# Reordering the seven-product projections: product and weight-preparation order, staged preparation in the look-ahead line, and the grouping of the FFN down projection

A Trainium2 kernel in Tile, reviewed for correctness before it was run.

## The reference

~~~python
import jax, jax.numpy as jnp
from jax import lax
import numpy as np
D_MODEL = 1024
BATCH = 1
SEQ = 512
DEPTH = 2
N_A = DEPTH // 2
N_B = DEPTH - N_A
N_HEADS = 16
HEAD_DIM = D_MODEL // N_HEADS
CONV_W = 3
D_FF = 2816
Q_BLOCK = 128
EPS = 1e-6
kernel_name = "yoco_shortconv_fox_hybrid"
def rmsnorm(x, g):
    xf = x.astype(jnp.float32)
    y = xf * lax.rsqrt(jnp.mean(xf * xf, axis=-1, keepdims=True) + EPS)
    return (y * g).astype(x.dtype)
def causal_dwconv(u, w):
    width = w.shape[0]
    s = u.shape[1]
    up = jnp.pad(u, ((0, 0), (width - 1, 0), (0, 0)))
    return sum(up[:, i:i + s] * w[i] for i in range(width))
def short_conv_mixer(xn, w_in, conv_w, w_out):
    proj = xn @ w_in
    b, c, h = jnp.split(proj, 3, axis=-1)
    u = causal_dwconv(c * h, conv_w)
    return (b * u) @ w_out
def conv_ffn(xn, w_up, conv_w, w_down):
    up = xn @ w_up
    a, g = jnp.split(up, 2, axis=-1)
    a = causal_dwconv(a, conv_w)
    return (jax.nn.silu(a) * g) @ w_down
def forgetting_attention(q, k, v, c):
    bsz, nh, s_len, hd = q.shape
    nb = s_len // Q_BLOCK
    scale = hd ** -0.5
    qb = q.reshape(bsz, nh, nb, Q_BLOCK, hd).transpose(2, 0, 1, 3, 4)
    cb = c.reshape(bsz, nh, nb, Q_BLOCK).transpose(2, 0, 1, 3)
    kpos = jnp.arange(s_len)
    def one_block(args):
        q_i, c_i, i = args
        s = jnp.einsum('bhqd,bhkd->bhqk', q_i, k, preferred_element_type=jnp.float32) * scale
        s = s + c_i[..., None] - c[:, :, None, :]
        qpos = i * Q_BLOCK + jnp.arange(Q_BLOCK)
        s = jnp.where(kpos[None, :] <= qpos[:, None], s, -jnp.inf)
        p = jax.nn.softmax(s, axis=-1)
        return jnp.einsum('bhqk,bhkd->bhqd', p.astype(v.dtype), v)
    o = lax.map(one_block, (qb, cb, jnp.arange(nb)))
    return o.transpose(1, 0, 3, 2, 4).reshape(bsz, s_len, nh * hd)
def setup_inputs(seed: int = 0) -> dict:
    key = jax.random.key(seed)
    ks = jax.random.split(key, 17)
    f32 = jnp.float32
    out_scale = (2 * DEPTH) ** -0.5
    def nrm(k, shape, scale):
        return jax.random.normal(k, shape, f32) * scale
    def gain(k, shape):
        return 1.0 + 0.02 * jax.random.normal(k, shape, f32)
    x = nrm(ks[0], (BATCH, SEQ, D_MODEL), 1.0)
    attn_norm = gain(ks[1], (DEPTH, D_MODEL))
    ffn_norm = gain(ks[2], (DEPTH, D_MODEL))
    a_w_in = nrm(ks[3], (N_A, D_MODEL, 3 * D_MODEL), D_MODEL ** -0.5)
    a_conv = nrm(ks[4], (N_A, CONV_W, D_MODEL), CONV_W ** -0.5)
    a_w_out = nrm(ks[5], (N_A, D_MODEL, D_MODEL), out_scale * D_MODEL ** -0.5)
    kv_norm = gain(ks[6], (D_MODEL,))
    w_kvf = jnp.concatenate([
        nrm(ks[7], (D_MODEL, 2 * D_MODEL), D_MODEL ** -0.5),
        nrm(ks[8], (D_MODEL, N_HEADS), 0.1 * D_MODEL ** -0.5),
    ], axis=1)
    b_f = jax.random.uniform(ks[9], (N_HEADS,), f32, 1.0, 6.0)
    k_norm = gain(ks[10], (HEAD_DIM,))
    b_w_qg = nrm(ks[11], (N_B, D_MODEL, 2 * D_MODEL), D_MODEL ** -0.5)
    q_norm = gain(ks[12], (N_B, HEAD_DIM))
    b_w_out = nrm(ks[13], (N_B, D_MODEL, D_MODEL), out_scale * D_MODEL ** -0.5)
    ffn_w_up = nrm(ks[14], (DEPTH, D_MODEL, 2 * D_FF), D_MODEL ** -0.5)
    ffn_conv = nrm(ks[15], (DEPTH, CONV_W, D_FF), CONV_W ** -0.5)
    ffn_w_down = nrm(ks[16], (DEPTH, D_FF, D_MODEL), out_scale * D_FF ** -0.5)
    return {"x": x, "attn_norm": attn_norm, "ffn_norm": ffn_norm,
            "a_w_in": a_w_in, "a_conv": a_conv, "a_w_out": a_w_out,
            "kv_norm": kv_norm, "w_kvf": w_kvf, "b_f": b_f, "k_norm": k_norm,
            "b_w_qg": b_w_qg, "q_norm": q_norm, "b_w_out": b_w_out,
            "ffn_w_up": ffn_w_up, "ffn_conv": ffn_conv, "ffn_w_down": ffn_w_down}
def reference(x, attn_norm, ffn_norm, a_w_in, a_conv, a_w_out, kv_norm, w_kvf, b_f,
              k_norm, b_w_qg, q_norm, b_w_out, ffn_w_up, ffn_conv, ffn_w_down):
    bsz, s_len, d = x.shape
    k = v = c = None
    for l in range(DEPTH):
        if l < N_A:
            xn = rmsnorm(x, attn_norm[l])
            x = x + short_conv_mixer(xn, a_w_in[l], a_conv[l], a_w_out[l])
        else:
            if l == N_A:
                h = rmsnorm(x, kv_norm)
                kvf = h @ w_kvf
                k_s = kvf[..., :d].reshape(bsz, s_len, N_HEADS, HEAD_DIM)
                v_s = kvf[..., d:2 * d].reshape(bsz, s_len, N_HEADS, HEAD_DIM)
                f_logit = (kvf[..., 2 * d:] + b_f).astype(jnp.float32)
                k = rmsnorm(k_s, k_norm).transpose(0, 2, 1, 3)
                v = v_s.transpose(0, 2, 1, 3)
                c = jnp.cumsum(jax.nn.log_sigmoid(f_logit), axis=1).transpose(0, 2, 1)
            j = l - N_A
            xn = rmsnorm(x, attn_norm[l])
            qg = xn @ b_w_qg[j]
            q = rmsnorm(qg[..., :d].reshape(bsz, s_len, N_HEADS, HEAD_DIM), q_norm[j])
            q = q.transpose(0, 2, 1, 3)
            o = forgetting_attention(q, k, v, c)
            o = o * jax.nn.sigmoid(qg[..., d:])
            x = x + o @ b_w_out[j]
        xn = rmsnorm(x, ffn_norm[l])
        x = x + conv_ffn(xn, ffn_w_up[l], ffn_conv[l], ffn_w_down[l])
    return x
_drawn_inputs = setup_inputs
def setup_inputs(seed=0):
    import zlib
    import numpy as np
    out = dict(_drawn_inputs(seed))
    spreads = {}
    factors = {'attn_norm': 3.323,
     'ffn_norm': 5.113,
     'kv_norm': 25.968,
     'k_norm': 24.21,
     'q_norm': 29.185}
    for name, (base, spread) in spreads.items():
        noise = np.random.default_rng([zlib.crc32(name.encode()), seed]).standard_normal(out[name].shape)
        drawn = base * np.exp(spread * noise) if base else spread * noise
        out[name] = __import__('jax').numpy.asarray(drawn.astype(out[name].dtype))
    for name, factor in factors.items():
        out[name] = (out[name] * factor).astype(out[name].dtype)
    return out
~~~

## The kernel before

This version passed the check below.

Parts that the change does not touch are left out, as marked.

~~~python
from contextlib import ExitStack, contextmanager
import concourse.bass as bass
import concourse.tile as tile
from concourse import mybir
from concourse._compat import with_exitstack
F32 = mybir.dt.float32
F32R = mybir.dt.float32r
BF16 = mybir.dt.bfloat16
AF = mybir.ActivationFunctionType
ALU = mybir.AluOpType
PSUM = bass.MemoryType.PSUM
DRAM = bass.MemoryType.DRAM
P = 128
T = 512
D = 1024
KT = D // P
HT = T // 2
H = 16
NP = H // 2
HD = 64
DFF = 2816
JT = DFF // P
NB = T // P
EPS = 1e-6
PG = {"mix": 0, "ffn0": 8, "kv": 16, "attn": 24, "ffn1": 32}
PC_A = 40
PC_F = (64, 64 + 66)
PC_QN = 196
PC_KN = 197
PC_BF = 198
NPAR = 208
C_ID = 0
C_MASK = 128
C_E = 256
C_ET = 384
NCST = 384 + 1024
@with_exitstack
def trunk(ctx: ExitStack, tc: tile.TileContext, x_t, a_in, a_out, up0, down0, wk, wv, wf, wqg, b_out,
          up1, down1, par, cst, out_t):
    nc = tc.nc
    const = ctx.enter_context(tc.tile_pool(name="const", bufs=1))
    misc = ctx.enter_context(tc.tile_pool(name="misc", bufs=8))
    small = ctx.enter_context(tc.tile_pool(name="small", bufs=3))
    normed_ = ctx.enter_context(tc.tile_pool(name="norm", bufs=16))
    banks = {n: ctx.enter_context(tc.tile_pool(name=n, bufs=b, space=PSUM))
             for n, b in (("mm", 2), ("st", 4), ("at", 2))}
    dram = ctx.enter_context(tc.tile_pool(name="dram", bufs=1, space=DRAM))
    pool = {}
    def stage(*sizes):
        pools = ExitStack()
        pool.clear()
        for name, bufs in sizes:
            pool[name] = pools.enter_context(tc.tile_pool(name=name, bufs=bufs))
        return pools
    count = [0]
    def new(pool, tag, shape, dtype, **kw):
        count[0] += 1
        return pool.tile(shape, dtype, tag=tag, name=f"{tag}_{count[0]}", **kw)
# ... lines 59 to 66 left out
    def R():
        return new(pool["raw"], "raw", [P, 2 * T], F32)
    def S():
        return new(pool["sum"], "sum", [P, 2 * T], F32)
# ... lines 71 to 76 left out
    pr = const.tile([P, NPAR], F32, tag="pr", name="pr")
    cs = const.tile([P, C_ET], F32, tag="cs", name="cs")
    dense = (("raw", 4), ("sum", 4), ("g", 32), ("w", 12))
    pools = stage(*dense)
    x = [G() for _ in range(KT)]
    ones = const.tile([P, P], F32R, tag="ones", name="ones")
    nc.vector.memset(ones.bitcast(F32), 1.0)
    busy = G(F32R)
    nc.vector.memset(busy.bitcast(F32), 0.0)
    idle = bank("at")
    one1 = const.tile([P, 16], F32, tag="one1", name="one1")
    nc.vector.memset(one1, 1.0)
    ident = cs[:, C_ID:C_ID + P]
    def parts(raw, n):
        step = 2 * T if "w" in pool else T
        for c0 in range(0, n, step):
            c1 = min(n, c0 + step)
            if step > T:
                hi, lo = W(F32R), W(F32R)
            else:
                hi, lo = new(pool["whi"], "whi", [P, T], F32R), new(pool["wlo"], "wlo", [P, T], F32R)
            w = c1 - c0
            nc.scalar.copy(out=hi[:, :w], in_=raw[:, c0:c1])
            nc.vector.tensor_tensor(out=lo[:, :w], in0=raw[:, c0:c1], in1=hi[:, :w].bitcast(F32), op=ALU.subtract)
            yield from ((hi[:, c:c + P], lo[:, c:c + P]) for c in range(0, w, P))
    def weights(src):
        raw = R()
        nc.sync.dma_start(out=raw, in_=src)
        yield from parts(raw, D)
    def mac(ps, lh, rh, first, last):
        for h in range(2):
            f = slice(h * T // 2, (h + 1) * T // 2)
            go, end = first and h == 0, last and h == 1
            nc.tensor.matmul(ps[:, f], lhsT=lh[0], rhs=rh[0][:, f], start=go, stop=False, skip_group_check=True)
            nc.tensor.matmul(ps[:, f], lhsT=lh[0], rhs=rh[1][:, f], start=False, stop=False, skip_group_check=True)
            nc.tensor.matmul(ps[:, f], lhsT=lh[1], rhs=rh[0][:, f], start=False, stop=end, skip_group_check=True)
    class Line:
        def __init__(self, ahead, loads):
            self.units, self.loaded, self.ready = [], 0, 0
            self.cap, self.rawcap = ahead, loads
            self.pending = []
        def add(self, unit):
            unit.line, unit.at = self, len(self.units)
            self.units.append(unit)
            return unit
        def load_to(self, n):
            while self.loaded < min(n, len(self.units)):
                self.units[self.loaded].load()
                self.loaded += 1
        def use(self, unit):
            need, k = 0, unit.at
            while k < len(self.units):
                need += self.units[k].size
                if need > self.cap and k > unit.at:
                    break
                k += 1
            self.load_to(k)
            while self.ready < k:
                self.pending.append(self.units[self.ready].prepare())
                next(self.pending[-1], None)
                self.ready += 1
            if unit.at + 1 == self.ready:
                self.mid()
            need, n = 0, self.ready
            while n < len(self.units):
                need += self.units[n].raws
                if need > self.rawcap:
                    break
                n += 1
            self.load_to(n)
        def mid(self):
            for p in self.pending:
                for _ in p:
                    pass
            self.pending = []
    class One:
        size, raws = 2, 1
        def __init__(self, src):
            self.src = src
        def load(self):
            self.raw = R()
            nc.sync.dma_start(out=self.raw, in_=self.src)
        def prepare(self):
            self.w = list(parts(self.raw, D))
            yield
    def gemm(unit, xs):
        unit.line.use(unit)
        unit.line.mid()
        ps = mmps()
        for k, w in enumerate(unit.w):
            mac(ps, w, xs[k], k == 0, k == KT - 1)
        return ps
    def gemm2(units, xs, hold=1):
        for unit in units:
            unit.line.use(unit)
            unit.line.mid()
        pss = [mmps() for _ in units]
        for ks in (range(KT - hold), range(KT - hold, KT)):
            for unit, ps in zip(units, pss):
                for k in ks:
                    mac(ps, unit.w[k], xs[k], k == 0, k == KT - 1)
        return pss
    def split(src, hi=None, lo=None, eng=None):
        hi = hi if hi is not None else G(F32R)
        lo = lo if lo is not None else G(F32R)
        nc.scalar.copy(out=hi, in_=src)
        (eng or nc.vector).tensor_tensor(out=lo, in0=src, in1=hi.bitcast(F32), op=ALU.subtract)
        return hi, lo
    def scaled_split(src, gain, at=None):
        hi, lo = at or (G(F32R), G(F32R))
        chain["split"] = nc.scalar.activation(out=hi, in_=src, func=AF.Copy, scale=gain)
        chain["low"] = nc.vector.scalar_tensor_tensor(out=lo, in0=src, scalar=gain, in1=hi.bitcast(F32),
# ... lines 189 to 191 left out
    def ordered(ins, to):
        if to is not None:
            tc.add_manual_dep(ins.ins, to.ins.name,
# ... lines 195 to 198 left out
    def in_order(*engines):
# ... lines 200 to 202 left out
        for eng in engines:
            own = [i for i in list(traced)[n:] if i.engine == eng.engine]
            for a, b in zip(own[:-1], own[1:]):
                tc.add_manual_dep(b, a.name, mybir.DependencyInfo(mybir.DependencyClass.NoSync,
# ... lines 207 to 221 left out
    class Norm:
# ... lines 223 to 232 left out
        def square(self, k, eng=None):
            sq = M()
            nc.scalar.activation(out=sq, in_=x[k], func=AF.Square)
            if self.acc is not None:
                (eng or nc.gpsimd).tensor_tensor(out=sq, in0=sq, in1=self.acc, op=ALU.add)
            self.acc = sq
        def finish(self):
            ps = bank("at")
            hi, lo = split(self.acc, M(F32R), M(F32R))
            nc.tensor.matmul(ps, lhsT=ones, rhs=hi, start=True, stop=False)
            nc.tensor.matmul(ps, lhsT=ones, rhs=lo, start=False, stop=True)
            v = new(const, "v1", [P, T], F32, bufs=1)
            r = new(const, "r", [P, T], F32, bufs=1)
# ... lines 246 to 260 left out
            nc.scalar.copy(out=blocks(hi), in_=src)
            nc.vector.tensor_tensor(out=blocks(lo), in0=src, in1=blocks(hi).bitcast(F32), op=ALU.subtract)
            for h, n in enumerate(names):
                ops[n] = hi[:, h * HT:(h + 1) * HT], lo[:, h * HT:(h + 1) * HT]
        g = G(F32R)
        nc.scalar.copy(out=g[:, 0:HT], in_=v[:, 2])
        nc.vector.tensor_tensor(out=g[:, HT:T], in0=v[:, 2], in1=g[:, 0:HT].bitcast(F32), op=ALU.subtract)
        ops["2"] = g[:, 0:HT], g[:, HT:T]
        return ops
    class Seven:
        size, raws = 7, 2
        def __init__(self, src, n):
            self.n, self.src = n, src
            self.b = n * P
        def load(self):
            b = self.b
            self.raw = R(), R()
            for h, r in enumerate(self.raw):
                nc.sync.dma_start(out=r[:, 0:2 * b], in_=self.src[:, 2 * h * b:2 * (h + 1) * b])
        def prepare(self):
            b, (r0, r1) = self.b, self.raw
            s, s2 = S(), S()
            nc.gpsimd.tensor_tensor(out=blocks(s[:, 0:2 * b], b), in0=blocks(r0[:, 0:2 * b], b),
                                    in1=blocks(r1[:, b:2 * b], b).to_broadcast([P, 2, b]), op=ALU.add)
            nc.gpsimd.tensor_tensor(out=s2[:, 0:b], in0=s[:, 0:b], in1=r0[:, b:2 * b], op=ALU.add)
            nc.gpsimd.tensor_tensor(out=s2[:, b:2 * b], in0=s2[:, 0:b], in1=r1[:, 0:b], op=ALU.add)
            self.w = {}
            for names, raw in (("75", s), ("14", r0), ("63", s2), ("2", r1)):
                n = len(names) * b
                hi = W(F32R)
                lo = hi[:, n:2 * n] if len(names) == 1 else W(F32R)
                nc.scalar.copy(out=hi[:, 0:n], in_=raw[:, 0:n])
                nc.vector.tensor_tensor(out=lo[:, 0:n], in0=raw[:, 0:n], in1=hi[:, 0:n].bitcast(F32), op=ALU.subtract)
                for h, m in enumerate(names):
                    self.w[m] = hi[:, h * b:(h + 1) * b], lo[:, h * b:(h + 1) * b]
                if names == "14":
                    yield
        def go(self, names, xs, ks):
            l, r = slice(0, HT), slice(HT, T)
            for m in names:
                ps = {"1": self.b0[:, l], "2": self.b0[:, l], "5": self.b0[:, r], "3": self.b0[:, r],
                      "7": self.b1[:, l], "4": self.b1[:, l], "6": self.b1[:, r]}[m]
                for p in ks:
                    c = slice(p * P, (p + 1) * P)
                    wh, wl = (z[:, c] for z in self.w[m])
                    xh, xl = xs[p][m]
                    nc.tensor.matmul(ps, lhsT=wh, rhs=xh, start=m in "57" and p == 0, stop=False, skip_group_check=True)
                    nc.tensor.matmul(ps, lhsT=wh, rhs=xl, start=False, stop=False, skip_group_check=True)
                    nc.tensor.matmul(ps, lhsT=wl, rhs=xh, start=False, stop=p == self.n - 1, skip_group_check=True)
        def begin(self):
            self.b0, self.b1 = mmps(), mmps()
            self.s = M()
            self.v = M()
        def early(self, names, xs, ks):
            last = self.n - 1 in ks
            for m in names:
                self.go(m, xs, ks)
                if last and m == "5":
                    nc.scalar.copy(out=self.s[:, 0:HT], in_=self.b0[:, HT:T])
                if last and m == "7":
                    nc.scalar.copy(out=self.s[:, HT:T], in_=self.b1[:, 0:HT])
                if last and m == "1":
                    nc.scalar.copy(out=self.v[:, HT:T], in_=self.b0[:, 0:HT])
        def sums(self):
            nc.gpsimd.tensor_tensor(out=self.s[:, 0:HT], in0=self.s[:, 0:HT], in1=self.s[:, HT:T], op=ALU.add)
            nc.vector.tensor_tensor(out=self.v[:, 0:HT], in0=self.v[:, HT:T], in1=self.b1[:, HT:T], op=ALU.subtract)
            nc.gpsimd.tensor_tensor(out=self.v[:, HT:T], in0=self.s[:, 0:HT], in1=self.v[:, 0:HT], op=ALU.add)
        def late(self, names, xs):
            self.go(names, xs, range(self.n))
    def added(sv, old, new_):
        l, r = slice(0, HT), slice(HT, T)
        (o0, o1), (x0, x1) = old, new_
        nc.gpsimd.tensor_tensor(out=o0[:, r], in0=o0[:, r], in1=sv.v[:, l], op=ALU.add)
        nc.vector.tensor_tensor(out=x1, in0=o1, in1=sv.v, op=ALU.subtract)
        nc.vector.tensor_tensor(out=x1[:, l], in0=x1[:, l], in1=sv.b1[:, l], op=ALU.subtract)
        return o0
    def conv(src, col):
# ... lines 338 to 340 left out
                                       in1=y[:, 1:T], op0=ALU.mult, op1=ALU.add)
        nc.vector.scalar_tensor_tensor(out=y[:, 2:T], in0=src[:, 0:T - 2], scalar=pr[:, col:col + 1],
                                       in1=y[:, 2:T], op0=ALU.mult, op1=ALU.add)
        return y
    def back(m, src=None):
        t = new(misc, "ld", [P, T], F32, bufs=3)
        nc.sync.dma_start(out=t, in_=(src or xsp)[m])
        return t
    def project(src, hs, norm, pss):
        for m in range(KT):
            if m < len(pss):
                ps = pss[m]
            else:
                ps = gemm(src[m], hs)
            old = back(m)
            x[m] = G()
            nc.vector.tensor_tensor(out=x[m], in0=ps, in1=old, op=ALU.add)
            if norm is not None:
                norm.add(m)
            nc.sync.dma_start(out=xsp[m], in_=x[m])
    class Project:
        def __init__(self, line, src, n):
            self.n = n
            self.sevens = [line.add(Seven(z, n)) for z in src]
        def run(self, xs, norm, last=False, hold=False, old=None):
            n, sevens = self.n, self.sevens
            if hold:
                for sv, names in zip(sevens[:2], ("5716", "571")):
                    sv.line.use(sv)
                    sv.begin()
                    sv.early(names, xs, range(n - 1))
                for sv, names in zip(sevens[:2], ("5716", "571")):
                    sv.early(names, xs, (n - 1,))
            for q, sv in enumerate(sevens):
                if hold and q < 2:
                    if q == 1:
                        sv.early("6", xs, range(n))
                else:
                    sv.line.use(sv)
                    sv.begin()
                    sv.early("5716", xs, range(n))
                sv.line.mid()
                olds = [back(m, old) for m in (2 * q, 2 * q + 1)]
                sv.sums()
                sv.late("342", xs)
                self.end(q, sv, norm, last, olds)
        def end(self, q, sv, norm, last, old):
            l, r = slice(0, HT), slice(HT, T)
            m0, m1 = 2 * q, 2 * q + 1
            for m in (m0, m1):
                x[m] = G()
            o0 = added(sv, old, (x[m0], x[m1]))
            if last:
                nc.scalar.dma_start(out=out_t[m1], in_=x[m1])
            if last and q == KT // 2 - 1:
                for f, eng in ((r, nc.scalar), (l, nc.sync)):
                    nc.vector.tensor_tensor(out=x[m0][:, f], in0=sv.b0[:, f], in1=o0[:, f], op=ALU.add)
                    eng.dma_start(out=out_t[m0][:, f], in_=x[m0][:, f])
            else:
                nc.vector.tensor_tensor(out=x[m0], in0=sv.b0, in1=o0, op=ALU.add)
                if last:
                    nc.sync.dma_start(out=out_t[m0], in_=x[m0])
            for m in (m0, m1):
                if norm is not None:
                    norm.add(m)
                if not last:
                    nc.sync.dma_start(out=xsp[m], in_=x[m])
    def half(f, k):
        return f[:, (k % 2) * T:(k % 2 + 1) * T]
    def mixer(line, norm, nxt, first):
        tiles_ = {}
        for i, c in [(1, 0), (1, 1), (1, 2)] + [(i, c) for i in range(2, KT) for c in range(3)]:
            tiles_[i, c] = line.add(One(a_in[i, c]))
        out = Project(line, a_out, KT // 2)
        seq = ffn_line(line, up0, down0)
        bu = []
        for i in range(KT):
            ph, pc, pb = first if i == 0 else (None, None, None)
            if i == 1:
                ph = early
            elif i:
                ph = gemm(tiles_[i, 0], norm.xs)
            if i == 0:
                early = gemm(tiles_[1, 0], norm.xs)
                r, _ = norm.finish()
                r2 = M()
                nc.scalar.activation(out=r2, in_=r, func=AF.Square)
            hr = M()
            nc.vector.tensor_tensor(out=hr, in0=ph, in1=r2, op=ALU.mult)
            if pc is None:
                pc = gemm(tiles_[i, 1], norm.xs)
            ch = M()
            nc.vector.tensor_tensor(out=ch, in0=pc, in1=hr, op=ALU.mult)
            u = conv(ch, PC_A + 3 * i)
            nc.gpsimd.tensor_tensor(out=u, in0=u, in1=r, op=ALU.mult)
            if pb is None:
                pb = gemm(tiles_[i, 2], norm.xs)
            if i % 2 == 0:
                f = S()
            nc.vector.tensor_tensor(out=half(f, i), in0=pb, in1=u, op=ALU.mult)
            if i % 2:
                bu.append(operands(f))
        out.run(bu, nxt, hold=True, old=x_t)
        return seq
    def ffn_line(line, up, down):
        seq, k0 = [], 0
        for j in range(JT):
            seq.append(("up", j, [line.add(One(up[j, c])) for c in range(2)]))
            if j in (6, 14, JT - 1):
                n = (j + 1) // 2 - k0
                seq.append(("down", j, Project(line, [z[:, 4 * k0 * P:4 * (k0 + n) * P] for z in down], n)))
                k0 += n
        return seq
    def ffn(seq, col, norm, nxt, last=False):
        r = None
        us, late = [], None
        for kind, j, w in seq:
            if kind == "down":
                if j < JT - 1:
                    w.run(us, None)
                    us = []
                else:
                    late()
                    w.run(us, nxt, last=last, hold=True)
                continue
            if late:
                late()
                late = None
            if j == 0:
                pa, pg = gemm2(w, norm.xs)
                r, _ = norm.finish()
            else:
                pa = gemm(w[0], norm.xs)
            a = M()
            nc.vector.tensor_tensor(out=a, in0=pa, in1=r, op=ALU.mult)
            y = conv(a, col + 3 * j)
# ... lines 477 to 481 left out
            if j % 2 == 0:
                f = S()
            def late(g=g, y=y, j=j, f=f):
                nc.gpsimd.tensor_tensor(out=half(f, j), in0=g, in1=y, op=ALU.mult)
                if j % 2:
                    us.append(operands(f))
    def attention(norm, nxt_norm):
        xkv = norm.xs
        use_exp_ln()
        csp = dram.tile([H, T], F32, tag="csp", name="csp")
# ... lines 492 to 494 left out
        E = const.tile([P, P], F32R, tag="E", name="E")
        identb = const.tile([P, P], BF16, tag="identb", name="identb")
        maskb = const.tile([P, P], BF16, tag="maskb", name="maskb")
        nc.vector.tensor_copy(out=E, in_=cs[:, C_E:C_E + P])
        nc.vector.tensor_copy(out=identb, in_=ident)
        nc.vector.tensor_copy(out=maskb, in_=cs[:, C_MASK:C_MASK + P])
        for q, (a, b) in enumerate(zip(etf, (et0, et1))):
            nc.sync.dma_start(out=a, in_=cst[:, C_ET + q * T:C_ET + (q + 1) * T])
            nc.vector.tensor_copy(out=b, in_=a)
        def ET(t):
            return (et0, et1)[t // 4][:, (t % 4) * P:(t % 4 + 1) * P]
        qg = const.tile([P, 16], F32, tag="qg", name="qg")[:, 0:1]
# ... lines 507 to 517 left out
        for half in range(2):
            pv = [bank(n) for n in (("mm", "mm", "st", "st"), ("st", "st", "mm", "mm"))[half]]
            for u in range(4):
                raw = R()
                nc.sync.dma_start(out=raw, in_=wv[half, u])
                w = []
                for c in (0, T):
                    hi = new(pool["whi"], "whi", [P, T], F32R)
                    lo = new(pool["wlo"], "wlo", [P, T], F32R)
                    nc.scalar.copy(out=hi, in_=raw[:, c:c + T])
                    nc.vector.tensor_tensor(out=lo, in0=raw[:, c:c + T], in1=hi.bitcast(F32), op=ALU.subtract)
                    w.append((hi, lo))
                def step(t, k2):
                    k = 2 * u + k2
                    q = slice(t * P, (t + 1) * P)
                    mac(pv[t], (xkv[k][0][:, q], xkv[k][1][:, q]), w[k2], k == 0, k == KT - 1)
                if u < 3:
                    for k2 in range(2):
                        for t in range(NB):
                            step(t, k2)
                    if half == 0 and u == 1:
                        r, v1 = norm.finish()
                    if half == 0 and u == 2:
                        rt = const.tile([P, 16], F32, tag="rt", name="rt")[:, 0:NB]
                        tp = bank("st")
                        for i in range(NB):
                            nc.tensor.transpose(out=tp[:, i * H:(i + 1) * H], in_=r[:H, i * P:(i + 1) * P],
                                                identity=ident[:H, :H])
                        nc.vector.tensor_copy(out=rt, in_=tp[:, 0:NB * H].rearrange("p (i h) -> p i h", h=H)[:, :, 0])
                else:
                    for t in range(NB):
                        for k2 in range(2):
                            step(t, k2)
            for t in range(NB):
                for e in range(2):
# ... lines 553 to 557 left out
                    nc.vector.scalar_tensor_tensor(out=v[:, :, 1 - e], in0=src, scalar=rt[:, t:t + 1],
                                                   in1=v[:, :, e].bitcast(F32), op0=ALU.mult, op1=ALU.subtract)
        pf = bank("at")
        for k in range(KT):
            nc.tensor.matmul(pf[:48], lhsT=whl[:, k, :], rhs=xkv[k][0], start=k == 0, stop=False)
            nc.tensor.matmul(pf[:48], lhsT=whl[:, k, :], rhs=xkv[k][1], start=False, stop=k == KT - 1)
        z, a, b = M(), M(), M()
        nc.scalar.copy(out=z[:H], in_=pf[32:48])
# ... lines 566 to 584 left out
        cq = const.tile([P, NB, H], F32, tag="cq", name="cq")
        def own_decay():
            tp = bank("st")
            for i in range(NB):
                nc.tensor.transpose(out=tp[:, i * H:(i + 1) * H], in_=cc[:H, i * P:(i + 1) * P],
                                    identity=ident[:H, :H])
            nc.vector.tensor_scalar_mul(out=cq.rearrange("p i h -> p (i h)"), in0=tp[:, 0:NB * H], scalar1=-1.0)
# ... lines 592 to 600 left out
        class Job:
# ... lines 602 to 604 left out
            def load(self):
                if self.w is None:
                    self.w = list(weights(self.src))
        def fill(n):
            while n > 0:
                able = [j for j in jobs[:2] if j.k < len(j.xs)]
                if able:
                    j = able[0]
                    if j.k == 0:
                        j.load()
                        j.ps = bank("mm")
                        if len(jobs) > 1 and j is jobs[0]:
                            jobs[1].load()
                    mac(j.ps, j.w[j.k], j.xs[j.k], j.k == 0, j.k == KT - 1)
# ... lines 619 to 626 left out
        nc.vector.tensor_scalar_mul(out=ev, in0=v1[:H], scalar1=EPS)
        def raw_head(ps, at=None):
            raw = at or G()
            nc.scalar.copy(out=raw, in_=ps)
            sq = M()
            nc.scalar.activation(out=sq, in_=ps, func=AF.Square)
            return raw, split(sq, M(F32R), M(F32R), nc.gpsimd)
        def sums(pss, m, sq, first, last):
            nc.tensor.matmul(pss[:H], lhsT=E[:, m * H:(m + 1) * H], rhs=sq[0], start=first, stop=False)
            nc.tensor.matmul(pss[:H], lhsT=E[:, m * H:(m + 1) * H], rhs=sq[1], start=False, stop=last)
        ys = []
        for _ in range(3):
# ... lines 639 to 641 left out
        def roots(pss, yy):
# ... lines 643 to 647 left out
            nc.vector.tensor_tensor(out=yy[32:48], in0=y[:H], in1=yy[:H].bitcast(F32), op=ALU.subtract)
        def normed(raw, yy, t, gain, eng=None):
            ps = bank("st")
            nc.tensor.matmul(ps, lhsT=ET(t), rhs=yy, start=True, stop=True)
            k = M()
            nc.vector.scalar_tensor_tensor(out=k, in0=raw, scalar=gain, in1=ps, op0=ALU.mult, op1=ALU.mult)
# ... lines 654 to 698 left out
        class Pair:
            def __init__(self, t):
# ... lines 701 to 704 left out
                self.mx, self.bb, self.sm = (new(small, tag, [P, 4, NB], F32)[:, 0:2] for tag in ("mx", "bb", "sm"))
            def at(self, e, i):
                if i == 3:
                    return self.sA[e]
# ... lines 709 to 720 left out
            def scores(self, i):
# ... lines 722 to 729 left out
                for e in range(2):
                    nc.tensor.matmul(pss[e][:, q], lhsT=identb, rhs=maskb, start=False, stop=True)
                    nc.vector.tensor_tensor_reduce(out=self.at(e, i), in0=pss[e][:, 0:w], in1=self.nck[e][:, 0:w],
                                                   op0=ALU.add, op1=ALU.max, scale=1.0, scalar=-3.0e38,
                                                   accum_out=self.mx[:, e, i:i + 1])
            def softmax(self, i):
# ... lines 736 to 739 left out
                for e in range(2):
                    s = self.at(e, i)
                    act_el(out=s, in_=s, func=AF.Exp, bias=bb[:, e:e + 1], scale=1.0, accum_out=sm[:, e:e + 1])
                nc.vector.reciprocal(out=sm, in_=sm)
                for e in range(2):
                    s = self.at(e, i)
                    nc.gpsimd.tensor_scalar(out=s, in0=s, scalar1=sm[:, e:e + 1], scalar2=1.0,
                                            op0=ALU.mult, op1=ALU.mult)
            def transposed(self, cols):
                ps = bank("st")
                for e, j, c0 in cols:
                    for i in range(j, NB):
                        d = c0 + (i - j) * P
                        nc.tensor.transpose(out=ps[:, d:d + P], in_=self.at(e, i)[:, j * P:(j + 1) * P],
                                            identity=ident)
                return split(ps, new(pool["pt"], "pt", [P, T], F32R), new(pool["pt"], "pt", [P, T], F32R))
            def pv(self, e, j, c0, hl, first=False, last=False):
                n = T - j * P
                half, c = divmod(self.t, 4)
                v = vs[j][2 * half + e][:, c * P:c * P + P]
                for q in range(2):
                    nc.tensor.matmul(self.po[e][:, j * P:T], lhsT=v, rhs=hl[q][:, c0:c0 + n],
                                     start=first and q == 0, stop=last and q == 1)
            def gate(self):
                o = M()
# ... lines 765 to 790 left out
        for t in range(NP + 1):
            more = t + 1 < NP
            prev, cur = cur, Pair(t) if t < NP else None
            if prev:
                prev.po = [bank("at"), bank("at")]
            if cur:
                cur.decay(q_, k_)
                cur.scores(0)
            if more and t % 2 == 1:
                need(qraw, t + 2)
                q_norm((t + 1) // 2)
# ... lines 802 to 806 left out
            if prev:
                a1 = prev.transposed([(0, 1, 0), (0, 3, 384)])
                prev.pv(0, 0, 0, a0, first=True)
            if cur:
                cur.softmax(1)
# ... lines 812 to 827 left out
            if prev:
                prev.pv(1, 0, 0, b0, first=True)
            fill(1)
            if more:
# ... lines 832 to 834 left out
            if prev:
                prev.pv(0, 2, 0, c2, last=True)
                prev.pv(1, 2, 256, c2)
            fill(1)
            if prev:
                prev.pv(1, 1, 0, b1)
                prev.pv(1, 3, 384, b1, last=True)
            fill(6)
            if prev:
# ... lines 844 to 848 left out
        for k in range(KT - 1):
            mac(ps2, w2[k], og[k], k == 0, False)
        og.append(ends[0])
        fill(2)
        mac(ps2, w2[KT - 1], og[KT - 1], False, True)
        kept.append(ps2)
        line = Line(8, 2)
        project([line.add(One(z)) if m >= len(kept) else None for m, z in enumerate(b_out)], og, nxt_norm, kept)
    use_exp_ln()
    xsp = dram.tile([KT, P, T], F32, tag="xsp", name="xsp")
    for _ in range(9):
        nc.tensor.matmul(idle, lhsT=ones, rhs=busy, start=True, stop=True)
    n1 = Norm("mix")
    first = [mmps() for _ in range(3)]
# ... lines 863 to 891 left out
    n2 = Norm("ffn0")
    line = Line(14, 4)
    n3 = Norm("kv")
    with tc.issue_after(chain["split"].ins), tc.issue_after(chain["low"].ins), in_order(*pinned):
        for k in range(KT):
            n1.square(k, nc.vector)
            x[k] = None
        seq = mixer(line, n1, n2, first)
        ffn(seq, PC_F[0], n2, n3)
    pools.close()
    n4 = Norm("ffn1")
    with stage(("raw", 3), ("whi", 4), ("wlo", 4), ("g", 42), ("pt", 6), ("s", 10)):
        attention(n3, n4)
    with stage(*dense):
        with in_order(*pinned):
            ffn(ffn_line(Line(14, 4), up1, down1), PC_F[1], n4, None, last=True)
def kernel(**inputs):
    import numpy as np
    import concourse.bacc as _bacc
    from concourse.bass_utils import run_bass_kernel_spmd as _run
    f = np.float32
    inp = {k: np.asarray(v) for k, v in inputs.items()}
    def tiles(w):
        k, m = w.shape
        return w.reshape(k // P, P, m // P, P).transpose(2, 1, 0, 3).reshape(m // P, P, k)
    def pairs(w, cuts):
        t = tiles(w)
        t = t.reshape(t.shape[0] // 2, 2, P, -1, 2, P)
        a = [t[:, i, :, c0:c1, e].reshape(t.shape[0], P, -1)
             for c0, c1 in zip(cuts[:-1], cuts[1:]) for i, e in ((0, 0), (1, 1), (0, 1), (1, 0))]
        return np.concatenate(a, axis=2)
    def columns(v):
        return v.reshape(-1, P).T
    arrays = {}
    arrays["x_t"] = inp["x"][0].T.reshape(KT, P, T)
    w = tiles(inp["a_w_in"][0]).reshape(3, KT, P, D)
    arrays["a_in"] = np.stack([w[2], w[1], w[0]], axis=1)
    arrays["a_out"] = pairs(inp["a_w_out"][0], (0, KT // 2))
    for l in range(2):
        u = tiles(inp["ffn_w_up"][l]).reshape(2, JT, P, D)
        arrays[f"up{l}"] = np.stack([u[0], u[1]], axis=1)
        arrays[f"down{l}"] = pairs(inp["ffn_w_down"][l], (0, 3, 7, JT // 2))
    wkvf = inp["w_kvf"]
    arrays["wk"] = tiles(wkvf[:, :D])
    arrays["wv"] = (wkvf[:, D:2 * D].reshape(4, 2, P, 2, 4, 2, HD).transpose(3, 0, 2, 1, 5, 4, 6)
                    .reshape(2, 4, P, 2 * T))
    arrays["wf"] = wkvf[:, 2 * D:].reshape(KT, P, H).transpose(1, 0, 2).reshape(P, KT * H)
    arrays["wqg"] = tiles(inp["b_w_qg"][0]).reshape(2, NP, P, D)
    arrays["b_out"] = tiles(inp["b_w_out"][0])
    par = np.zeros((P, NPAR), f)
    for name, v in (("mix", inp["attn_norm"][0]), ("ffn0", inp["ffn_norm"][0]), ("kv", inp["kv_norm"]),
                    ("attn", inp["attn_norm"][1]), ("ffn1", inp["ffn_norm"][1])):
        par[:, PG[name]:PG[name] + KT] = columns(v)
    par[:, PC_A:PC_A + 24] = inp["a_conv"][0].reshape(3, KT, P).transpose(2, 1, 0).reshape(P, 24)
    for l in range(2):
        par[:, PC_F[l]:PC_F[l] + 66] = inp["ffn_conv"][l].reshape(3, JT, P).transpose(2, 1, 0).reshape(P, 66)
    par[:, PC_QN] = np.concatenate([inp["q_norm"][0]] * 2)
    par[:, PC_KN] = np.concatenate([inp["k_norm"]] * 2)
    par[:H, PC_BF] = inp["b_f"]
    arrays["par"] = par
    cst = np.zeros((P, NCST), f)
    cst[:, C_ID:C_ID + P] = np.eye(P)
    cst[:, C_MASK:C_MASK + P] = np.triu(np.ones((P, P)), 1) * -1.0e30
    for t in range(NP):
        for e in range(2):
            cst[64 * e:64 * e + 64, C_E + t * H + 2 * t + e] = 1.0
            for row in (0, 32):
                cst[row + 2 * t + e, C_ET + t * P + 64 * e:C_ET + t * P + 64 * e + 64] = 1.0
    arrays["cst"] = cst
    arrays = {k: np.ascontiguousarray(v) for k, v in arrays.items()}
    nc = _bacc.Bacc("TRN2", target_bir_lowering=False, num_devices=1)
    order = ["x_t", "a_in", "a_out", "up0", "down0", "wk", "wv", "wf", "wqg", "b_out", "up1", "down1", "par", "cst"]
    args = [nc.dram_tensor(k, arrays[k].shape, F32, kind="ExternalInput").ap() for k in order]
    args.append(nc.dram_tensor("out_t", (KT, P, T), F32, kind="ExternalOutput").ap())
    with tile.TileContext(nc) as tc:
        trunk(tc, *args)
    r = _run(nc, [arrays], core_ids=[0])
    got = np.asarray(r.results[0]["out_t"])
    return np.ascontiguousarray(got.reshape(D, T).T)[None]
~~~

## The change

Each seven-product projection now starts with product 1, whose weights come straight from the loaded raw tile. Matmuls can therefore begin before the Pool engine has formed the weight sums for products 7, 5, 6 and 3. Preparation is cut into three stages, and a new `step()` brings the second held unit as far as the weights its early products need. The late products run as 2, 3, 4, and the down projection is regrouped from 3+4+4 to 4+4+3 pairs so that the last, held group is the short one.

~~~diff
--- before.py
+++ after.py
@@ -134,17 +134,18 @@
             while self.ready < k:
                 self.pending.append(self.units[self.ready].prepare())
                 next(self.pending[-1], None)
                 self.ready += 1
-            if unit.at + 1 == self.ready:
-                self.mid()
             need, n = 0, self.ready
             while n < len(self.units):
                 need += self.units[n].raws
                 if need > self.rawcap:
                     break
                 n += 1
             self.load_to(n)
+        def step(self):
+            for p in self.pending:
+                next(p, None)
         def mid(self):
             for p in self.pending:
                 for _ in p:
                     pass
@@ -284,17 +285,17 @@
                                     in1=blocks(r1[:, b:2 * b], b).to_broadcast([P, 2, b]), op=ALU.add)
             nc.gpsimd.tensor_tensor(out=s2[:, 0:b], in0=s[:, 0:b], in1=r0[:, b:2 * b], op=ALU.add)
             nc.gpsimd.tensor_tensor(out=s2[:, b:2 * b], in0=s2[:, 0:b], in1=r1[:, 0:b], op=ALU.add)
             self.w = {}
-            for names, raw in (("75", s), ("14", r0), ("63", s2), ("2", r1)):
+            for names, raw in (("14", r0), ("75", s), ("63", s2), ("2", r1)):
                 n = len(names) * b
                 hi = W(F32R)
                 lo = hi[:, n:2 * n] if len(names) == 1 else W(F32R)
                 nc.scalar.copy(out=hi[:, 0:n], in_=raw[:, 0:n])
                 nc.vector.tensor_tensor(out=lo[:, 0:n], in0=raw[:, 0:n], in1=hi[:, 0:n].bitcast(F32), op=ALU.subtract)
                 for h, m in enumerate(names):
                     self.w[m] = hi[:, h * b:(h + 1) * b], lo[:, h * b:(h + 1) * b]
-                if names == "14":
+                if names in ("14", "75"):
                     yield
         def go(self, names, xs, ks):
             l, r = slice(0, HT), slice(HT, T)
             for m in names:
@@ -303,9 +304,9 @@
                 for p in ks:
                     c = slice(p * P, (p + 1) * P)
                     wh, wl = (z[:, c] for z in self.w[m])
                     xh, xl = xs[p][m]
-                    nc.tensor.matmul(ps, lhsT=wh, rhs=xh, start=m in "57" and p == 0, stop=False, skip_group_check=True)
+                    nc.tensor.matmul(ps, lhsT=wh, rhs=xh, start=m in "17" and p == 0, stop=False, skip_group_check=True)
                     nc.tensor.matmul(ps, lhsT=wh, rhs=xl, start=False, stop=False, skip_group_check=True)
                     nc.tensor.matmul(ps, lhsT=wl, rhs=xh, start=False, stop=p == self.n - 1, skip_group_check=True)
         def begin(self):
             self.b0, self.b1 = mmps(), mmps()
@@ -364,26 +365,28 @@
             self.sevens = [line.add(Seven(z, n)) for z in src]
         def run(self, xs, norm, last=False, hold=False, old=None):
             n, sevens = self.n, self.sevens
             if hold:
-                for sv, names in zip(sevens[:2], ("5716", "571")):
+                for sv, names in zip(sevens[:2], ("1576", "157")):
                     sv.line.use(sv)
+                    if sv is sevens[1]:
+                        sv.line.step()
                     sv.begin()
                     sv.early(names, xs, range(n - 1))
-                for sv, names in zip(sevens[:2], ("5716", "571")):
+                for sv, names in zip(sevens[:2], ("1576", "157")):
                     sv.early(names, xs, (n - 1,))
             for q, sv in enumerate(sevens):
                 if hold and q < 2:
                     if q == 1:
                         sv.early("6", xs, range(n))
                 else:
                     sv.line.use(sv)
                     sv.begin()
-                    sv.early("5716", xs, range(n))
+                    sv.early("1576", xs, range(n))
                 sv.line.mid()
                 olds = [back(m, old) for m in (2 * q, 2 * q + 1)]
                 sv.sums()
-                sv.late("342", xs)
+                sv.late("234", xs)
                 self.end(q, sv, norm, last, olds)
         def end(self, q, sv, norm, last, old):
             l, r = slice(0, HT), slice(HT, T)
             m0, m1 = 2 * q, 2 * q + 1
@@ -445,9 +448,9 @@
     def ffn_line(line, up, down):
         seq, k0 = [], 0
         for j in range(JT):
             seq.append(("up", j, [line.add(One(up[j, c])) for c in range(2)]))
-            if j in (6, 14, JT - 1):
+            if j in (8, 16, JT - 1):
                 n = (j + 1) // 2 - k0
                 seq.append(("down", j, Project(line, [z[:, 4 * k0 * P:4 * (k0 + n) * P] for z in down], n)))
                 k0 += n
         return seq
@@ -929,9 +932,9 @@
     arrays["a_out"] = pairs(inp["a_w_out"][0], (0, KT // 2))
     for l in range(2):
         u = tiles(inp["ffn_w_up"][l]).reshape(2, JT, P, D)
         arrays[f"up{l}"] = np.stack([u[0], u[1]], axis=1)
-        arrays[f"down{l}"] = pairs(inp["ffn_w_down"][l], (0, 3, 7, JT // 2))
+        arrays[f"down{l}"] = pairs(inp["ffn_w_down"][l], (0, 4, 8, JT // 2))
     wkvf = inp["w_kvf"]
     arrays["wk"] = tiles(wkvf[:, :D])
     arrays["wv"] = (wkvf[:, D:2 * D].reshape(4, 2, P, 2, 4, 2, HD).transpose(3, 0, 2, 1, 5, 4, 6)
                     .reshape(2, 4, P, 2 * T))
~~~

## The check

The check is the build for the chip, then a run in the instruction-level simulator with its race detector on. The run must end, and the outputs must be finite and agree with the reference within bounds. The ways it can end:

A. it passes
B. a data race: two accesses to the same memory (SBUF, PSUM or DRAM) that nothing orders, a PSUM bank conflict among them
C. a semaphore race: a wait that different increments can meet, or an increment or clear that is not ordered with a wait and can change what the wait sees
D. deadlock or hang: instructions wait on each other for ever, whether the build finds the cycle, the simulator stops, or the run times out
E. NaN or inf turns up in an output or on the way
F. wrong values: finite, but they differ from the reference by more than the check allows
G. a read of memory that was never written or still holds another tile's data, or an access out of bounds
H. the build refuses the kernel: no space, an operand or instruction that the hardware rules do not allow, or a check of the builder such as low-precision accumulation
I. the chip stops the program with an error

## The review, before the run

**PSUM bits.** Products 1, 2, 5 and 3 share `b0`; 7, 4 and 6 share `b1`. With order "1576" the first write to `b0` is product 1 and the first to `b1` is product 7, and the flag is now `m in "17" and p == 0`. The Trainium skill's page on PSUM says a starting matmul clears the bits of its whole bank, so 5 and 6 then overwrite and 2, 3, 4 accumulate. The copies into `s` and `v` still follow their own product, before any late product. Safe.

**Grouping.** `j in (8, 16, 21)` gives n = 4, 4, 3, matching the cuts (0, 4, 8, 11). When the down units run, `us` holds pairs 0-3, 4-7 and 8-10. The break is still after an even `j`, so the pending `late` closure crosses it as before. Four pairs take about 28 of the 32 `g` slots, as the mixer already did. Safe.

**Missing keys in `self.w`.** The `mid()` inside `use` is gone. Every `gemm` calls `mid()`, and the last Ones look ahead to the first Seven (2+7=9, within the cap of 14), so `sevens[0]` is complete before its use. In hold mode the second unit has "14", then "75" after `step()`, which covers "157". No KeyError.

**Steady state of the `w` slots (12).** A full unit (7) plus "14" of the next (2) makes 9. `mid()` brings 14, but the "75" pair of the current unit is released by its early products, which are traced earlier. Safe.

**Hold mode and the `w` slots.** This is the doubtful place. First writes in code order:
- `sevens[0]`: 7 tiles.
- `use(sevens[0])` prepares `sevens[1]` to its first yield: "14" hi and lo, making 9.
- `use(sevens[1])` looks ahead 7+7=14, not above the cap, so it also starts `sevens[2]`: "14" hi and lo, making 11.
- `step()` walks all of `pending`: "75" hi of `sevens[1]` is 12 and its lo is 13. Then "75" hi and lo of `sevens[2]` are 14 and 15.

Tile 13 needs a release. No tile of `sevens[0]` is free: "14" waits for late product 4, "63" for late 3, "2" for late 2. "75" waits for products 5 and 7 at p = n-1. Those come in the second loop, `sv.early(names, xs, (n - 1,))`, after `sevens[1].early("157", xs, range(n - 1))`. Product 5 of `sevens[1]` reads exactly tile 13, through `lhsT=wl`.

In TensorE program order this is a cycle: `sevens[1]` product 5 waits for its low weights. They wait for a slot, and the slot waits for matmuls queued behind that product 5.

If the scheduler may move those matmuls forward, a second cycle stands in the way. Product 5 of `sevens[0]` writes `b0`, which must wait for the ScalarE copy of product 1 out of the same bank. In ScalarE order that copy is behind the "75" copy of `sevens[2]` (tile 14), which waits for the same "75" release.

The old version stayed clear. Its first yield already included "75" and "14", so `sevens[1]` held its early weights at 7+4=11. Only tiles of `sevens[2]` waited. Products 5 and 7 came first and needed no ScalarE copy.

What decides is `in_order(*pinned)`, whose list is not shown. If it holds TensorE or ScalarE, one of the two cycles closes. If both are free, the scheduler can run the p = n-1 matmuls early and escape. The deliberate interleaving in the hold path suggests that at least one is pinned. The first hit would be the mixer's `out.run(bu, nxt, hold=True, old=x_t)`, while the kernel is built.

**Others.** `raw` and `sum` waits hang only on preparation and operand work that does not need the stuck matmuls. DMA and PSUM ordering comes from Tile. The regrouping only changes the order of fp32 sums.

Least trust: `step()` together with the look-ahead of `use(sevens[1])` against 12 `w` slots.

A 0.20, B 0.01, C 0.01, D 0.71, E 0.01, F 0.03, G 0.01, H 0.02, I 0.00

Forecast: D.

## The result

The version deadlocked.

~~~text
DeadlockException: Deadlock detected!
Tile ld_264_1956 (needed by I-1957, InstDMACopy from kernel.py::348) is waiting for a slot of tag 'ld' of pool 'misc' (bufs=3); all of that tag's slots are held by ld_253_1878, ld_254_1880, ld_263_1954.
Tile w_240_1799 (needed by I-1801, InstTensorTensor from kernel.py::294) is waiting for a slot of tag 'w' of pool 'w' (bufs=12); all of that tag's slots are held by w_200_1537, w_201_1538, w_204_1545, w_205_1546, w_206_1549, w_207_1550, w_208_1553, w_225_1737, w_226_1738, w_235_1790, w_236_1791, w_239_1798.
Tile raw_237_1794 (needed by I-1795, InstDMACopy from kernel.py::159) is waiting for a slot of tag 'raw' of pool 'raw' (bufs=4); all of that tag's slots are held by raw_181_1302, raw_203_1542, raw_227_1741, raw_228_1742.
If the tiles on a line above must be live at the same time, raise bufs= for their tag or give some of them another tag.
  line 969, in kernel: with tile.TileContext(nc) as tc:
~~~

## The repair

A later version passed the same check. Against the failing version:

~~~diff
--- before.py
+++ after.py
@@ -117,20 +117,20 @@
             self.pending = []
         def add(self, unit):
             unit.line, unit.at = self, len(self.units)
             self.units.append(unit)
             return unit
         def load_to(self, n):
             while self.loaded < min(n, len(self.units)):
                 self.units[self.loaded].load()
                 self.loaded += 1
-        def use(self, unit):
-            need, k = 0, unit.at
+        def use(self, unit, since=None):
+            need, k = 0, (since or unit).at
             while k < len(self.units):
                 need += self.units[k].size
                 if need > self.cap and k > unit.at:
                     break
                 k += 1
             self.load_to(k)
             while self.ready < k:
                 self.pending.append(self.units[self.ready].prepare())
                 next(self.pending[-1], None)
@@ -361,28 +361,29 @@
             nc.sync.dma_start(out=xsp[m], in_=x[m])
     class Project:
         def __init__(self, line, src, n):
             self.n = n
             self.sevens = [line.add(Seven(z, n)) for z in src]
         def run(self, xs, norm, last=False, hold=False, old=None):
             n, sevens = self.n, self.sevens
             if hold:
                 for sv, names in zip(sevens[:2], ("1576", "157")):
-                    sv.line.use(sv)
+                    sv.line.use(sv, sevens[0])
                     if sv is sevens[1]:
                         sv.line.step()
                     sv.begin()
                     sv.early(names, xs, range(n - 1))
                 for sv, names in zip(sevens[:2], ("1576", "157")):
                     sv.early(names, xs, (n - 1,))
             for q, sv in enumerate(sevens):
                 if hold and q < 2:
                     if q == 1:
+                        sv.line.use(sv)
                         sv.early("6", xs, range(n))
                 else:
                     sv.line.use(sv)
                     sv.begin()
                     sv.early("1576", xs, range(n))
                 sv.line.mid()
                 olds = [back(m, old) for m in (2 * q, 2 * q + 1)]
                 sv.sums()
                 sv.late("234", xs)
~~~

## Which parts matter

Each of these was run through the same check:

- only the part of the repair at lines 126 to 127 (from `def use(self, unit):`) of the failing version: deadlocked, as before
- only the part of the repair at lines 380 to 380 (from `sv.early("6", xs, range(n))`) of the failing version: deadlocked, as before
- the repair without its part at lines 370 to 370 (from `sv.line.use(sv)`) of the failing version: deadlocked, as before

## Why

The fault is in the hold branch of `Project.run`. `sv.line.use(sv)` for `sevens[1]`, followed by `sv.line.step()`, asks for more `w` slots than the 12 of `("w", 12)` before, in code order, any tile of `sevens[0]` has its last reader.

**Who is who.** Each `new` call takes one number, and the numbers in the message match the code order:
- `w_200`, `w_201`, `w_204` to `w_208`: the seven tiles of `sevens[0]` ("14", then "75", "63", "2").
- `w_225`, `w_226`: "14" of `sevens[1]`, prepared in `use(sevens[0])`.
- 229 to 232: the four tiles of `sevens[0].begin()`.
- `w_235`, `w_236`: "14" of `sevens[2]`. `use(sevens[1])` starts its sum at `unit.at`, so 7 + 7 = 14 is within the cap, although `sevens[0]` still holds seven tiles.
- `w_239`, `w_240`: "75" of `sevens[1]`, taken in `step()`.

That is 7 + 2 + 2 + 1 = 12 holders, and `w_240` is the thirteenth. It is first written by the `lo` subtract, the `InstTensorTensor` at line 294.

The run is the mixer's. The ffn's held runs come after 21 + 44 `One` units of three numbers each plus the eight `x` tiles, which is already 203.

**Code order and the wait.**
1. The holders are first written, `w_204` and `w_205` ("75" of `sevens[0]`) among them.
2. `step()` needs `w_240`, the waiter.
3. `sevens[1].early("157", xs, range(n - 1))` reads `w_240` as `wl` in product 5.
4. The second loop, `sv.early(names, xs, (n - 1,))`, holds the last readers of `w_204` and `w_205`. Every other tile of `sevens[0]` is read later still.

So `w_240` waits for a release that lies behind its own reader. If TensorE is kept in code order, that closes the cycle. If ScalarE is, another one closes. Product 5 at p = n-1 must wait for the copy of product 1 out of the same bank `b0`, and that copy stands behind the "75" copy of `sevens[2]`, which also lacks a slot. The content of `pinned` is left out, so the evidence does not settle which cycle held.

**The other two lines are followers.** By the load counts, `raw_181` and `raw_203` are the second raw tiles of `sevens[1]` and `sevens[2]`, kept for their "2" split. `raw_227` and `raw_228` are `sevens[3]`. `raw_237` is a `One.load` of the ffn (line 159). The `ld` tiles are the `back` loads of q = 0 and q = 1, freed only after the stalled products.

**The repair.** `use(sv, sevens[0])` with `(since or unit).at` starts the sum at the still-held first unit: 7 + 7 + 7 = 21 exceeds 14, so `sevens[2]` is not started. `step()` then touches `sevens[1]` alone: 7 + 2 + 2 = 11 slots. This is a cure, because the demand really falls below 12.

The runs agree. Without the line-370 part the kernel still deadlocks. Lines 126 to 127 alone change nothing, since `since` defaults to `None`. They are needed because line 370 passes the argument.

The added `sv.line.use(sv)` at q = 1 does not cure the deadlock; alone it still deadlocks. By the code it replaces the look-ahead just removed. Without it `sevens[2]` would reach `early("1576", ...)` with only "14" prepared, and `self.w["5"]` would be missing (not run).

The repair leaves the flags `m in "17"`, the order "234" and the 4+4+3 grouping untouched and passes, so none of them has to be undone. Raising `bufs` for `w` is not run. Before the first release the branch wants 15 tiles.

## On a chip

The exception is raised at `with tile.TileContext(nc) as tc:` while the kernel is built, so no program reaches a chip. If the same slot waits were emitted as semaphore waits, the engines would be expected to hang, since the Trainium skill's page "Debugging Trainium Hangs" names unsatisfiable waits as a cause of hangs; nothing shown ran that.

## The review in hindsight

The review forecast D and named the place. The deciding step was to lay the first writes of tag `w` out in code order through both `use` calls, and to notice that "`step()` walks all of `pending`" while `sevens[2]` had already been started. Its count "making 11", then "12 and its lo is 13", is the tool's list exactly: twelve holders, with `w_240` the low half of "75".

It then asked, for each tile of `sevens[0]`, which product releases it, and found the earliest release behind the product 5 that reads the waiting tile. It also placed the first hit correctly in the mixer's held run.

It left open which engine order closes the cycle, because the list `pinned` is not printed. The message does not settle that either. The remark that `raw` waits do not need the stuck matmuls does not hold: `raw_237` does appear in the message, because the remaining preparation of `sevens[1]` and `sevens[2]` is itself stuck on `w`. That is a follower and does not change the forecast.

## What to carry to other kernels

When look-ahead preparation is cut into finer stages, count slots per tag in code order up to the first possible release, and count units already prepared but not yet consumed. A window that starts at the current unit undercounts when an earlier unit is held open. For each tile that must wait, find the holder whose last reader comes first in code order, and check whether that reader, or what it waits for on another engine, stands behind the waiter or the waiter's own reader. A helper that advances everything pending can also take slots for units not yet needed.
